# A change to a kernel

A Trainium2 kernel in raw Bass. Each change is traced through the code before it is run; then its result is given, and at the end why.

## The inputs

From the reference program:

~~~python
D_MODEL = 1024
BATCH = 1
SEQ = 1024
DEPTH = 1
CHUNK = 64
NORM_EPS = 1e-6
NEG_INF = -1e30
SWA_HEADS = 8
SWA_KV_HEADS = 2
SWA_HEAD_DIM = 64
SWA_WINDOW = 128
SWA_WINDOW_CHUNKS = SWA_WINDOW // CHUNK
DIFF_HEADS = 4
DIFF_HEAD_DIM = 64
DIFF_Q_BLOCK = 128
A_Q = SWA_HEADS * SWA_HEAD_DIM
A_KV = SWA_KV_HEADS * SWA_HEAD_DIM
B_QK = DIFF_HEADS * 2 * DIFF_HEAD_DIM
B_V = DIFF_HEADS * 2 * DIFF_HEAD_DIM
N_BRANCHES = 2
GATE_W = N_BRANCHES * D_MODEL
SPLIT_WIDTHS = (A_Q, A_KV, A_KV, B_QK, B_QK, B_V, GATE_W)
IN_WIDTH = sum(SPLIT_WIDTHS)
PEER_HEADS = 8
PEER_N_KEYS = 128
PEER_EXPERTS = PEER_N_KEYS * PEER_N_KEYS
PEER_QUERY_DIM = 256
PEER_HALF = PEER_QUERY_DIM // 2
PEER_TOPK = 16
PEER_TOKEN_BLOCK = 128
kernel_name = "hybrid_swa_sink_diffattn_peer_block"
_drawn_inputs = setup_inputs
def setup_inputs(seed: int = 0) -> dict:
    key = jax.random.key(seed)
    ks = jax.random.split(key, 18)
    D = D_MODEL
    nrm = lambda k, shape, s: jax.random.normal(k, shape, jnp.float32) * s
    return {
        "x": nrm(ks[0], (BATCH, SEQ, D), 1.0),
        "norm_mix_g": 1.0 + nrm(ks[1], (DEPTH, D), 0.02),
        "w_in": nrm(ks[2], (DEPTH, D, IN_WIDTH), D ** -0.5),
        "gate_bias": nrm(ks[3], (DEPTH, GATE_W), 0.1),
        "sinks": nrm(ks[4], (DEPTH, SWA_HEADS), 0.5),
        "diff_lambda": nrm(ks[5], (DEPTH, 4, DIFF_HEAD_DIM), 0.1),
        "diff_subln_g": 1.0 + nrm(ks[6], (DEPTH, 2 * DIFF_HEAD_DIM), 0.02),
        "w_up_a": nrm(ks[7], (DEPTH, A_Q, D), A_Q ** -0.5),
        "w_up_b": nrm(ks[8], (DEPTH, B_V, D), B_V ** -0.5),
        "w_out": nrm(ks[9], (DEPTH, D, D), D ** -0.5),
        "norm_ffn_g": 1.0 + nrm(ks[10], (DEPTH, D), 0.02),
        "peer_wq": nrm(ks[11], (DEPTH, D, PEER_HEADS * PEER_QUERY_DIM), D ** -0.5),
        "peer_subkeys": nrm(ks[12], (DEPTH, PEER_HEADS, 2, PEER_N_KEYS, PEER_HALF), PEER_HALF ** -0.5),
        "peer_u": nrm(ks[13], (DEPTH, PEER_EXPERTS, D), D ** -0.5),
        "peer_v": nrm(ks[14], (DEPTH, PEER_EXPERTS, D), PEER_HEADS ** -0.5),
        "norm_final_g": 1.0 + nrm(ks[15], (D,), 0.02),
    }
def setup_inputs(seed=0):
    import zlib
    import numpy as np
    out = dict(_drawn_inputs(seed))
    spreads = {}
    factors = {'sinks': 6.239, 'diff_subln_g': 3.192, 'norm_final_g': 8.196, 'norm_ffn_g': 3.649}
    for name, (base, spread) in spreads.items():
        noise = np.random.default_rng([zlib.crc32(name.encode()), seed]).standard_normal(out[name].shape)
        drawn = base * np.exp(spread * noise) if base else spread * noise
        out[name] = __import__('jax').numpy.asarray(drawn.astype(out[name].dtype))
    for name, factor in factors.items():
        out[name] = (out[name] * factor).astype(out[name].dtype)
    return out
~~~

## The kernel

This version passes the check below. Parts that the changes do not touch are left out, as marked.

~~~python
import numpy as np
import concourse.bass as bass
from concourse import mybir
from concourse.alu_op_type import AluOpType as ALU
F32 = mybir.dt.float32
F32R = mybir.dt.float32r
BF16 = mybir.dt.bfloat16
U32 = mybir.dt.uint32
ACT = mybir.ActivationFunctionType
AX = mybir.AxisListType
ds = bass.ds
P = 128
D = 1024
T = 1024
KT = D // P
TT = T // P
HALF = 512
# ... lines 18 to 21 left out
WC = 256
SWA_HEADS, DIFF_HEADS = 8, 4
LAMBDA_INIT = 0.2
PH, NK, TOPK = 8, 128, 16
# ... lines 26 to 48 left out
        at = C_DIFF + h * 1024
        c[:, at:at + 1024] = np.where(k // CHUNK <= q // CHUNK, -8 * slope * np.abs(q - k), -8e30)
    return c
class Space:
    def __init__(self, nc):
        self.nc, self.n, self.sems = nc, 0, []
        self.base = 16512
        self.banks = nc.alloc_psum_tensor("banks", [P, 8, 512], F32)
    def at(self, name, kb, shape, dtype=F32):
        self.n += 1
        return self.nc.alloc_sbuf_tensor_at(f"{name}_{self.n}", shape, dtype, offset=self.base + int(kb * 1024))
    def sem(self, name):
        self.n += 1
        self.sems.append(self.nc.alloc_semaphore(f"{name}_{self.n}"))
        return self.sems[-1]
    def recycle(self):
        self.nc.clear_and_free_semaphores(self.sems)
        self.nc.all_engine_barrier()
        self.sems = []
def f32(ap):
    return ap.bitcast(F32)
# ... lines 70 to 72 left out
def norm_transpose(nc, sp, ident, src, gain, hi, lo, kb):
    xr = sp.at("norm_x", kb, [P, 2, D])
    xs = sp.at("norm_scaled", kb + 8, [P, 2, D])
    gb = sp.at("norm_gain", kb + 16, [P, D])
    junk = sp.at("norm_squares", kb + 20, [P, D])
    small = sp.at("norm_small", 206, [P, 8])
    bank = sp.banks
    x_in = [sp.sem("x_in0"), sp.sem("x_in1")]
    gain_in, eps_set, sumsq, std, rstd = (sp.sem(s) for s in ("gain_in", "eps_set", "sumsq", "std", "rstd"))
    scaled, turned, hi_done, lo_done = (
        sp.sem(s) for s in ("scaled", "turned", "hi_done", "lo_done"))
    rows = src.rearrange("(t p) d -> t p d", p=P)
    ss, sd, rs, eps = small[:, 0:2], small[:, 2:4], small[:, 4:6], small[:, 6:7]
    with nc.Block() as block:
        @block.sync
        def _(eng):
            eng.dma_start(gb[:, :], gain[0].partition_broadcast(P)).then_inc(gain_in, 16)
            with eng.Fori(0, TT // 2) as i:
                for u in range(2):
                    eng.wait_ge(scaled, 2 * i + u + 1)
                    eng.dma_start(xr[:, u, :], rows[2 * i + u, :, :]).then_inc(x_in[u], 16)
# ... lines 94 to 145 left out
        def _(eng):
            with eng.Fori(0, TT // 2) as i:
                for u in range(2):
                    eng.wait_ge(scaled, 2 * i + u + 3)
                    for b in range(2):
                        eng.wait_ge(lo_done, 4 * i + 2 * u + b + 1)
                        for k in range(4):
                            last = nc.tensor.transpose(bank[:, 2 * u + b, k * P:(k + 1) * P],
                                                       xs[:, u, (4 * b + k) * P:(4 * b + k + 1) * P], ident)
                        last.then_inc(turned, 1)
def three_pass(nc, out, ah, al, bh, bl, first, last):
    nc.tensor.matmul(out, ah, bh, start=first, stop=False)
    nc.tensor.matmul(out, ah, bl, start=False, stop=False)
    return nc.tensor.matmul(out, al, bh, start=False, stop=last)
def project(nc, sp, xh, xl, kb, loop_pairs, loop_cols, loop_dst, rest):
# ... lines 161 to 163 left out
    bank = sp.banks
    w_in = [sp.sem("w_in0"), sp.sem("w_in1")]
    hi_done, split, job, free_act, free_dve = (
        sp.sem(s) for s in ("w_hi_done", "w_split", "job", "bank_free_act", "bank_free_dve"))
    n_loop = 2 * loop_pairs
    arrived, count = {}, [16 * loop_pairs] * 2
    for r, (_, sources, _) in enumerate(rest):
# ... lines 171 to 179 left out
    with nc.Block() as block:
        @block.sync
        def _(eng):
            with eng.Fori(0, loop_pairs) as i:
                for u in range(2):
                    eng.wait_ge(split, 2 * i + u + 1)
                    eng.dma_start(raw[u][:, :, :], loop_cols(2 * i + u)).then_inc(w_in[u], 16)
            for r, (_, sources, _) in enumerate(rest):
                c = n_loop + r
                eng.wait_ge(split, c + 1)
                for at, src in sources:
                    eng.dma_start(raw[c % 2][:, :, at:at + src.shape[2]], src).then_inc(w_in[c % 2], 16)
# ... lines 192 to 249 left out
        def _(eng):
            eng.sem_inc(job, 8)
            def chunk(c, u, kind):
                eng.wait_ge(split, c + 3)
                for j in range(4):
                    eng.wait_ge(free_act if j < 2 else free_dve, 2 * c + j % 2 + 1)
                    for at, n, tile, half in pieces(kind, j):
                        for k in range(KT):
                            o = bank[:, 4 * u + j, at:at + n]
                            if half is None:
                                t = slice(tile * P, (tile + 1) * P)
                                cols = slice(0, WC) if kind == "V" else slice(P, WC)
# ... lines 262 to 274 left out
def attention(nc, sp, ident, table, qkT, va, vb, sinks, diff_lambda):
# ... lines 276 to 286 left out
    bank = sp.banks
# ... lines 288 to 299 left out
        sp.sem(n) for n in ("tables_in", "small_in", "lam_sum", "lam_exp", "lam_ready"))
    scored, masked, exped, weighed, turned, out_t, valued, out_o, dve = (
        sp.sem(n) for n in ("scored", "masked", "exped", "weighed", "turned", "wT_ready", "valued", "o_out", "dve"))
    def q_tile(kind, h):
        return (T_QA if kind == "swa" else T_QB) + h
    with nc.Block() as block:
        @block.sync
        def _(eng):
            eng.dma_start(tab[:, :], table[:, C_SWA:C_END]).then_inc(tables_in, 16)
            eng.dma_start(sink[:, :], sinks[0].partition_broadcast(P)).then_inc(small_in, 16)
            eng.dma_start(lp[:, :, :], diff_lambda[0].partition_broadcast(P)).then_inc(small_in, 16)
        @block.tensor
        def _(eng):
            def scores(n):
                kind, i, h, kts = items[n]
# ... lines 315 to 325 left out
            def turn(n):
                kind, i, h, kts = items[n]
# ... lines 328 to 334 left out
            def values(n):
                kind, i, h, kts = items[n]
# ... lines 337 to 361 left out
        def _(eng):
# ... lines 363 to 376 left out
            def mask(n):
                kind, i, h, kts = items[n]
# ... lines 379 to 395 left out
            def weigh(n):
                kind, i, h, kts = items[n]
# ... lines 398 to 414 left out
            def output(n):
                kind, i, h, _ = items[n]
# ... lines 417 to 428 left out
        def _(eng):
            eng.wait_ge(lam_sum, 2)
            nc.scalar.activation(lam[:, 2:4], lam[:, 0:2], ACT.Exp).then_inc(lam_exp, 1)
            def exps(n):
                kind, i, h, kts = items[n]
# ... lines 434 to 441 left out
            def out_turned(n):
                kind, i, h, kts = items[n]
# ... lines 444 to 453 left out
def finish_heads(nc, sp, oT, oh, ol, subln_g):
    sq = sp.at("head_squares", 160, [P, 4, T])
    sd = sp.at("head_std", 176, [P, 2, T])
    ones = sp.at("mean_matrix", 184, [P, P])
    g = sp.at("subln_gain", 184.5, [P, 2])
    eps = sp.at("head_eps", 184.75, [P, 1])
    bank = sp.banks
    g_in, made, squared, meaned, std, dve, hi_swa, hi_diff = (
        sp.sem(n) for n in ("g_in", "const_set", "squared", "meaned", "std", "dve", "hi_swa", "hi_diff"))
# ... lines 463 to 465 left out
        def _(eng):
            with nc.allow_non_contiguous_dma(reason="128 gains, one to a partition"):
                eng.dma_start(g[:, 0:1], subln_g.rearrange("o d -> d o")).then_inc(g_in, 16)
        @block.scalar
        def _(eng):
            for h in range(4):
                nc.scalar.activation(sq[:, h, :], oT[:, T_QB + h, :], ACT.Square).then_inc(squared, 1)
            eng.wait_ge(made, 2)
            for h in range(4):
                eng.wait_ge(meaned, h + 1)
                if h >= 2:
                    eng.wait_ge(dve, 4 * (h - 1) + 1)
                nc.scalar.activation(sd[:, h % 2, :], pair[h], ACT.Sqrt, bias=eps[:, 0:1]).then_inc(std, 1)
            for h in range(4):
                nc.scalar.activation(oh[:, h, :], oT[:, T_QA + h, :], ACT.Copy).then_inc(hi_swa, 1)
# ... lines 481 to 503 left out
        def _(eng):
            eng.wait_ge(made, 1)
            for h in range(4):
                eng.wait_ge(squared, h + 1)
                for b in range(2):
                    last = nc.tensor.matmul(bank[:, 2 * h + b, :], ones[:, :], sq[:, h, b * 512:(b + 1) * 512],
                                            start=True, stop=True)
                last.then_inc(meaned, 1)
def gate_and_up(nc, sp, xh, xl, oh, ol, mT, w_in, gate_bias, w_up_a, w_up_b):
# ... lines 513 to 517 left out
    bank = sp.banks
# ... lines 519 to 522 left out
    loaded = [sp.sem(f"loaded{s}") for s in range(3)]
    hi_done = [sp.sem(f"hi_done{s}") for s in range(3)]
    split = [sp.sem(f"split{s}") for s in range(3)]
# ... lines 526 to 528 left out
    with nc.Block() as block:
        @block.sync
        def _(eng):
            with nc.allow_non_contiguous_dma(reason="2048 biases, one to a partition"):
                eng.dma_start(bias[:, :], gate_bias.rearrange("o (t p) -> p (o t)", p=P)).then_inc(bias_in, 16)
            with eng.Fori(0, KT) as j:
                for s in range(2):
                    eng.wait_ge(split[s], j + 1)
                    eng.dma_start(raw[s][:, :, :], w_in3[:, :, ds(GL + s * D + j * P, P)]).then_inc(loaded[s], 16)
                eng.wait_ge(split[2], j + 1)
                for a in (1, 0):
                    eng.dma_start(raw[2][a * HD:(a + 1) * HD, 0:4, :], ua[a, :, :, ds(j * P, P)]).then_inc(loaded[2], 16)
                eng.dma_start(raw[2][:, 4:8, :], ub[:, :, ds(j * P, P)]).then_inc(loaded[2], 16)
        @block.scalar
        def _(eng):
            eng.wait_ge(bias_in, 16)
            with eng.Fori(0, KT) as j:
                for s in range(3):
                    eng.wait_ge(loaded[s], (16 if s < 2 else 48) * (j + 1))
                    eng.wait_ge(multiplied[s], j + 1)
                    nc.scalar.activation(wh[s][:, :, :], raw[s][:, :, :], ACT.Copy).then_inc(hi_done[s], 1)
                eng.wait_ge(sig_free, j + 1)
                for s in range(2):
                    eng.wait_ge(multiplied[s], j + 2)
                    nc.scalar.activation(sg[s][:, :], pair[s], ACT.Sigmoid,
                                         bias=bias[:, ds(8 * s + j, 1)]).then_inc(squashed[s], 1)
        @block.vector
        def _(eng):
            for s in range(3):
                eng.sem_inc(split[s], 1)
            eng.sem_inc(sig_free, 1)
            with eng.Fori(0, KT) as j:
                for s in range(3):
                    eng.wait_ge(hi_done[s], j + 1)
                    nc.vector.tensor_tensor(wl[s][:, :, :], raw[s][:, :, :], f32(wh[s][:, :, :]),
                                            ALU.subtract).then_inc(split[s], 1)
                eng.wait_ge(multiplied[2], j + 2)
                for s in range(2):
                    eng.wait_ge(squashed[s], j + 1)
                    nc.vector.tensor_tensor(sg[s][:, :], sg[s][:, :], pair[2 + s], ALU.mult).then_inc(mixed, 1)
# ... lines 569 to 572 left out
        def _(eng):
            for s in range(3):
                eng.sem_inc(multiplied[s], 1)
            with eng.Fori(0, KT) as j:
                for s in range(2):
                    eng.wait_ge(split[s], j + 2)
# ... lines 579 to 586 left out
                eng.wait_ge(split[2], j + 2)
# ... lines 588 to 594 left out
def mix_out(nc, sp, mT, x, w_out, x1):
# ... lines 596 to 602 left out
    bank = sp.banks
    pair = [bank[:, 2 * u:2 * u + 2, :].rearrange("p b c -> p (b c)") for u in range(2)]
    wo = w_out.rearrange("(k p) c -> p k c", p=P)
    xt = x.rearrange("(t p) d -> t p d", p=P)
    x1t = x1.rearrange("(t p) d -> t p d", p=P)
    w_in = [sp.sem("wo_in0"), sp.sem("wo_in1")]
    x_in = [sp.sem("x_in0"), sp.sem("x_in1")]
    stored = [sp.sem("stored0"), sp.sem("stored1")]
    w_hi, w_lo, m_hi, m_lo, multiplied, added, y_free = (
        sp.sem(n) for n in ("w_hi", "w_lo", "m_hi", "m_lo", "multiplied", "added", "y_free"))
    NC = D // WC
    with nc.Block() as block:
        @block.sync
        def _(eng):
            for c in range(NC):
                if c >= 2:
                    eng.wait_ge(w_lo, c - 1)
                eng.dma_start(raw[c % 2][:, :, :], wo[:, :, c * WC:(c + 1) * WC]).then_inc(w_in[c % 2], 16)
            with eng.Fori(0, TT // 2) as i:
                for u in range(2):
                    eng.wait_ge(added, 2 * i + u + 1)
                    eng.dma_start(xr[u][:, :], xt[2 * i + u, :, :]).then_inc(x_in[u], 16)
        @block.gpsimd
        def _(eng):
            eng.sem_inc(y_free, 2)
            with eng.Fori(0, TT // 2) as i:
                for u in range(2):
                    eng.wait_ge(added, 2 * i + u + 3)
                    eng.dma_start(x1t[2 * i + u, :, :], y[u][:, :]).then_inc(stored[u], 16)
                    eng.wait_ge(stored[u], 16 * i + 16)
                    eng.sem_inc(y_free, 1)
        @block.scalar
        def _(eng):
            for c in range(NC):
                eng.wait_ge(w_in[c % 2], 16 * (c // 2) + 16)
                nc.scalar.activation(wh[:, :, c * WC:(c + 1) * WC], raw[c % 2][:, :, :], ACT.Copy).then_inc(w_hi, 1)
            with eng.Fori(0, TT // 2) as i:
                for u in range(2):
                    eng.wait_ge(multiplied, 2 * i + u + 1)
                    nc.scalar.activation(mh[u][:, :, :], mT[:, :, ds((2 * i + u) * P, P)], ACT.Copy).then_inc(m_hi, 1)
        @block.vector
        def _(eng):
            eng.sem_inc(added, 2)
            for c in range(NC):
                eng.wait_ge(w_hi, c + 1)
                at = (slice(None), slice(None), slice(c * WC, (c + 1) * WC))
                nc.vector.tensor_tensor(wl[at], raw[c % 2][:, :, :], f32(wh[at]), ALU.subtract).then_inc(w_lo, 1)
            def split(t, u):
                eng.wait_ge(m_hi, t + 1)
                nc.vector.tensor_tensor(ml[u][:, :, :], mT[:, :, ds(t * P, P)], f32(mh[u][:, :, :]),
                                        ALU.subtract).then_inc(m_lo, 1)
# ... lines 654 to 684 left out
def turn_subkeys(nc, sp, ident, subkeys, skT):
    raw = sp.at("subkeys", 128, [P, HP, P])
    bank = sp.banks
    key_in, turned = sp.sem("key_in"), sp.sem("turned")
    with nc.Block() as block:
        @block.sync
        def _(eng):
            eng.dma_start(raw[:, :, :], subkeys.rearrange("h q n d -> n (h q) d")).then_inc(key_in, 16)
        @block.tensor
        def _(eng):
            eng.wait_ge(key_in, 16)
            for hp in range(HP):
                last = nc.tensor.transpose(bank[:, hp // 4, (hp % 4) * P:(hp % 4 + 1) * P], raw[:, hp, :], ident)
            last.then_inc(turned, 1)
        @block.scalar
        def _(eng):
            eng.wait_ge(turned, 1)
            nc.scalar.activation(skT[:, :, :], bank[:, 0:4, :].rearrange("p b (q n) -> p (b q) n", n=P), ACT.Copy)
def select_experts(nc, sp, ident, qT, skT, picks, table, kb):
# ... lines 704 to 708 left out
    hot = sp.at("rank_match", kb + 40, [P, PH, TOPK, TOPK])
# ... lines 710 to 720 left out
    bank = sp.banks
    iota_in, q_here, scored, s_here, exp_in, exped, found_all, turned, picked, dve = (
        sp.sem(n) for n in ("iota_in", "q_here", "scored", "s_here", "exp_in", "exped", "found_all", "turned",
                            "picked", "dve"))
    s_free, steady = sp.sem("s_free"), sp.sem("steady")
    LINKS = 24
    with nc.Block() as block:
        @block.sync
        def _(eng):
            eng.dma_start(iota16[:, :], table[:, C_IOTA16:C_IOTA16 + TOPK]).then_inc(iota_in, 16)
        @block.gpsimd
        def _(eng):
            with eng.Fori(0, TT) as t:
                eng.wait_ge(scored, t + 1)
                nc.gpsimd.tensor_copy(qs[:, :, :], qT[:, :, ds(t * P, P)]).then_inc(q_here, 1)
        @block.tensor
        def _(eng):
            eng.sem_inc(scored, 1)
            with eng.Fori(0, TT) as t:
# ... lines 740 to 749 left out
                last.then_inc(turned, 1)
        @block.scalar
        def _(eng):
            eng.sem_inc(s_here, 1)
            eng.sem_inc(picked, 1)
            with eng.Fori(0, TT) as t:
                eng.wait_ge(scored, t + 2)
                eng.wait_ge(s_free, t + 1)
                nc.scalar.activation(s[:, :, :], bank[:, 0:4, :].rearrange("p b (q n) -> p (b q) n", n=NK),
                                     ACT.Copy).then_inc(s_here, 1)
                eng.wait_ge(exp_in, t + 1)
                nc.scalar.activation(e[:, :, :], e[:, :, :], ACT.Exp).then_inc(exped, 1)
                eng.wait_ge(turned, t + 1)
                nc.scalar.activation(picks[:, :, ds(t * P, P)],
                                     bank[:, 4, 0:3 * P].rearrange("p (m t) -> p m t", m=3),
                                     ACT.Copy).then_inc(picked, 1)
        @block.vector
        def _(eng):
            eng.sem_inc(s_free, 1)
            eng.wait_ge(iota_in, 16)
            with eng.Fori(0, TT) as t:
# ... lines 771 to 805 left out
                nc.vector.tensor_tensor(e[:, :, :], best[:, :, :], rep(best[:, :, 0], 2, TOPK),
                                        ALU.subtract).then_inc(exp_in, 1)
# ... lines 808 to 811 left out
                f = top_f[:, :, :].rearrange("p (h q) k -> p h q k", q=2)
                for q in range(2):
                    link(nc.vector.tensor_tensor(
                        hot[:, :, :, :].rearrange("p h k r -> p (h k) r"),
                        rep(rank_f[:, q, :, :].rearrange("p h k -> p (h k)"), 2, TOPK),
                        rep(iota16[:, :], 1, PH * TOPK), ALU.is_equal))
                    link(nc.vector.tensor_tensor(hot[:, :, :, :], hot[:, :, :, :],
                                                 rep(f[:, :, q, :], 2, TOPK), ALU.mult))
                    link(nc.vector.tensor_reduce(found[:, q, :], hot[:, :, :, :].rearrange("p h k r -> p (h k) r"),
                                                 axis=AX.X, op=ALU.add))
                eng.wait_ge(exped, t + 1)
                link(nc.vector.tensor_reduce(norm[:, 0, :], e[:, :, :], axis=AX.X, op=ALU.add))
                link(nc.vector.reciprocal(norm[:, 1, :], norm[:, 0, :]))
                nc.vector.tensor_tensor(found[:, 2, :].rearrange("p (h k) -> p h k", h=PH), e[:, :, :],
                                        rep(norm[:, 1, :], 2, TOPK), ALU.mult).then_inc(found_all, 1)
                eng.wait_ge(turned, t + 1)
# ... lines 828 to 834 stand in the diff
    iota = sp.at("iota_each", kb + 10, [P, NK, B], BF16)
    iota_f = sp.at("iota", kb + 12, [P, NK])
    rest = sp.at("weight_rest", kb + 12.5, [P, T])
    first = [sp.at("first_hot", kb + 12.5 + 2 * z, [P, NK, B], BF16) for z in range(2)]
# ... lines 839 to 861 stand in the diff
            def link(ins):
                n[0] += 1
                ins.then_inc(split, 1)
                eng.wait_ge(split, n[0])
            nc.vector.tensor_copy(keys[:, :, :], picks[:, 0:2, :])
            link(nc.vector.tensor_copy(part[:, 0, :], picks[:, 2, :]))
            link(nc.vector.tensor_tensor(rest[:, :], picks[:, 2, :], part[:, 0, :], ALU.subtract))
            link(nc.vector.tensor_copy(part[:, 1, :], rest[:, :]))
            link(nc.vector.tensor_tensor(rest[:, :], rest[:, :], part[:, 1, :], ALU.subtract))
            link(nc.vector.tensor_copy(part[:, 2, :], rest[:, :]))
            eng.wait_ge(iota_in, 16)
            link(nc.vector.tensor_copy(iota[:, :, :], rep(iota_f[:, :], 2, B)))
            def match(m, z):
                nc.vector.tensor_tensor(second[z][:, :, :], iota[:, :, :], rep(keys[:, 1, ds(m * B, B)], 1, NK),
                                        ALU.is_equal).then_inc(matched, 1)
            def body(i, last):
                for z in range(2):
                    m = 2 * i + z
                    eng.wait_ge(used, m + 1)
                    nc.vector.tensor_tensor(first[z][:, :, :], iota[:, :, :], rep(keys[:, 0, ds(m * B, B)], 1, NK),
                                            ALU.is_equal).then_inc(hot, 1)
                    if not (last and z == 1):
                        eng.wait_ge(weighed, 3 * m + 3)
                        match(m + 1, 1 - z)
                    eng.wait_ge(matched, m + 1)
                    for w in range(3):
                        nc.vector.tensor_tensor(scaled[z][w][:, :, :], second[z][:, :, :],
                                                rep(part[:, w, ds(m * B, B)], 1, NK), ALU.mult).then_inc(weighed, 1)
            eng.sem_inc(weighed, 3)
# ... lines 891 to 895 left out
        def _(eng):
            eng.sem_inc(used, 2)
            with eng.Fori(0, T // (2 * B)) as i:
                for z in range(2):
                    m = 2 * i + z
                    eng.wait_ge(hot, m + 1)
                    eng.wait_ge(weighed, 3 * m + 6)
                    eng.wait_ge(out, m + 1)
                    for t in range(B):
                        o = bank[:, 2 * z + t // 4, (t % 4) * P:(t % 4 + 1) * P]
                        for w in range(3):
                            last = nc.tensor.matmul(o, scaled[z][w][:, :, t], first[z][:, :, t],
                                                    start=w == 0, stop=w == 2)
                    last.then_inc(used, 1)
        @block.scalar
        def _(eng):
            eng.sem_inc(out, 2)
            for u in range(2):
                eng.sem_inc(stored[u], 16)
            with eng.Fori(0, TT // 2) as i:
                for u in range(2):
                    eng.wait_ge(stored[u], 16 * i + 16)
                    with eng.Fori(0, TURNS // 2) as h:
                        for z in range(2):
                            eng.wait_ge(used, (2 * i + u) * TURNS + 2 * h + z + 3)
# ... lines 921 to 953 stand in the diff
            body(i, False, False)
        body(TURNS - 1, False, True)
# ... lines 956 to 976 stand in the diff
            def turn(n, e, value, wait_bank=True):
                eng.wait_ge(u_in[e], value)
                if wait_bank:
                    eng.wait_ge(ulo, n)
# ... lines 981 to 1001 stand in the diff
                        for x in range(2):
                            y = 2 * b + x
                            last = three_pass(nc, o, ah[y][:, t], al[y][:, t], vh[y][:, cols], vl[y][:, cols],
                                              x == 0, x == 1)
                    last.then_inc(summed, 1)
            turn(0, 0, 16, False)
            def body(i, first, last):
                for s in range(TURN):
# ... lines 1010 to 1027 stand in the diff
                for s in range(TURN):
# ... lines 1029 to 1044 stand in the diff
            def body(i, first, last):
# ... lines 1046 to 1094 stand in the diff
            eng.wait_ge(eps_set, 1)
            nc.scalar.activation(sd, ss, ACT.Sqrt, bias=eps, scale=1.0 / D).then_inc(std, 1)
        @block.vector
        def _(eng):
            nc.vector.memset(eps, EPS).then_inc(eps_set, 1)
            eng.wait_ge(gain_in, 16)
# ... lines 1101 to 1132 stand in the diff
    id_in = sp.sem("ident_in")
    with nc.Block() as block:
        @block.sync
        def _(eng):
            eng.dma_start(ident, table[:, C_ID:C_ID + P]).then_inc(id_in, 16)
            eng.wait_ge(id_in, 16)
    xh = sp.at("xnT_hi", 0, [P, KT, T], F32R)
    xl = sp.at("xnT_lo", 32, [P, KT, T], F32R)
    norm_transpose(nc, sp, ident, x2, norm_mix_g, xh, xl, 136)
    qkT = sp.at("qkT", 64, [P, 13, T])
    va = sp.at("v_window", 116, [P, TT, P])
    vb = sp.at("v_diff", 120, [P, TT, 4 * P])
    wi = w_in[0].rearrange("(k p) c -> p k c", p=P)
    def tile_half(base, c, j):
        at = ds(base + 2 * c + j // 2, 1)
        return qkT[:, at, (j % 2) * HALF:(j % 2 + 1) * HALF].rearrange("p o t -> p (o t)")
    rest = []
# ... lines 1150 to 1157 left out
                     lambda j, c=c: vb[:, 2 * j:2 * j + 2, c * WC:(c + 1) * WC]))
    project(nc, sp, xh, xl, 136, 2, lambda c: wi[:, :, ds(QB + c * WC, WC)],
            lambda c, j: tile_half(T_QB, c, j), rest)
    attention(nc, sp, ident, table, qkT, va, vb, sinks, diff_lambda)
    oh = sp.at("o_hi", 96, [P, 8, T], F32R)
    ol = sp.at("o_lo", 128, [P, 8, T], F32R)
    finish_heads(nc, sp, qkT, oh, ol, diff_subln_g)
    mT = sp.at("mergedT", 64, [P, KT, T])
    gate_and_up(nc, sp, xh, xl, oh, ol, mT, w_in[0], gate_bias, w_up_a[0], w_up_b[0])
    mix_out(nc, sp, mT, x2, w_out[0], x1)
    sp.recycle()
    xh = sp.at("xn2T_hi", 0, [P, KT, T], F32R)
    xl = sp.at("xn2T_lo", 32, [P, KT, T], F32R)
    norm_transpose(nc, sp, ident, x1, norm_ffn_g, xh, xl, 136)
    qT = sp.at("peer_qT", 64, [P, HP, T])
    wq = peer_wq[0].rearrange("(k p) c -> p k c", p=P)
    def q_half(c, j):
# ... lines 1175 to 1193 stand in the diff
    import concourse.bacc as bacc
    from concourse.bass_utils import run_bass_kernel_spmd
    nc = bacc.Bacc("TRN2", target_bir_lowering=False, num_devices=1)
    arrays = {"table_dram": constant_table()}
    arrays.update((f"{n}_dram", np.ascontiguousarray(inputs[n])) for n in _INPUTS)
    aps = [nc.dram_tensor(n, a.shape, F32, kind="ExternalInput").ap() for n, a in arrays.items()]
    out = nc.dram_tensor("out_dram", (1, T, D), F32, kind="ExternalOutput").ap()
    block_kernel(nc, *aps, out)
    r = run_bass_kernel_spmd(nc, [arrays], core_ids=[0])
    return r.results[0]["out_dram"]
~~~

## The check

Each version is built for the chip and then run in the instruction-level simulator with its race detector on. The run must end, and the outputs must be finite and agree with the reference within bounds. A version can fail by a data race, a semaphore race, a deadlock, NaN or inf, wrong values, a read of memory that it has not written, or a refusal by the build. The simulator fills memory that was never written with NaN and refuses most reads of bytes that still belong to an earlier tile. The race detector takes semaphore waits and drains, with what follows from them, as order. Queue order serves between TensorE's matmuls and transposes, except in the row-tile case below; on another engine it does not order a compute instruction's write after an earlier compute instruction's read, whatever the distance. It also counts as data races, when nothing orders them, two engines on one PSUM bank and 32-partition quadrant, reads included; two matmuls from different row tiles of one tiling mode into one bank and quadrant; and two Pool instructions in which different Q7 cores both read or both write the same 16 partitions, the cores being counted from each operand's start partition. A wait on an engine's compute instruction covers its earlier compute instructions. Most reads of SBUF or PSUM bytes last written under another tensor's name are refused, padding included.

## Change 1, to the kernel above

~~~diff
--- before.py
+++ after.py
@@ -828,7 +828,7 @@
                 assert n[0] <= LINKS, n[0]
                 if n[0] < LINKS:
                     eng.sem_inc(dve, LINKS - n[0])
-def expert_weights(nc, sp, picks, table, gd, kb):
+def expert_weights(nc, sp, picks, table, gd, kb, kb_stage, xl, parked, late):
     B = 8
     keys = sp.at("pick_keys", kb, [P, 2, T], BF16)
     part = sp.at("weight_parts", kb + 4, [P, 3, T], BF16)
@@ -839,23 +839,31 @@
     second = [sp.at("second_hot", kb + 16.5 + 2 * z, [P, NK, B], BF16) for z in range(2)]
     scaled = [[sp.at("second_scaled", kb + 20.5 + 6 * z + 2 * m, [P, NK, B], BF16) for m in range(3)]
               for z in range(2)]
-    stage = [sp.at("weights_stage", 64 + 64 * u, [P, NK, P]) for u in range(2)]
+    stage = [sp.at("weights_stage", kb_stage + 64 * u, [P, NK, P]) for u in range(2)]
     bank = sp.banks
-    iota_in, split, hot, matched, weighed, used, out = (
-        sp.sem(n) for n in ("iota_in", "split", "hot", "second_matched", "weighed", "hot_used", "g_out"))
+    iota_in, fetched, split, hot, matched, weighed, used, out = (
+        sp.sem(n) for n in ("iota_in", "fetched", "split", "hot", "second_matched", "weighed", "hot_used", "g_out"))
     stored = [sp.sem("stored0"), sp.sem("stored1")]
     TURNS = P // B
     with nc.Block() as block:
         @block.sync
         def _(eng):
             eng.dma_start(iota_f[:, :], table[:, C_IOTA:C_IOTA + NK]).then_inc(iota_in, 16)
-            with eng.Fori(0, TT // 2) as i:
+            def store(t, u, a0=0, a1=NK):
+                return eng.dma_start(gd[a0:a1, :, ds(t * P, P)].rearrange("a b t -> b a t"), stage[u][:, a0:a1, :])
+            with eng.Fori(0, TT // 2 - 1) as i:
                 for u in range(2):
                     eng.wait_ge(out, (2 * i + u + 1) * TURNS + 2)
-                    eng.dma_start(gd[:, :, ds((2 * i + u) * P, P)].rearrange("a b t -> b a t"),
-                                  stage[u][:, :, :]).then_inc(stored[u], 16)
-            for u in range(2):
-                eng.wait_ge(stored[u], 16 * (TT // 2) + 16)
+                    store(2 * i + u, u).then_inc(stored[u], 16)
+            eng.wait_ge(out, (TT - 1) * TURNS + 2)
+            store(TT - 2, 0).then_inc(stored[0], 16)
+            eng.wait_ge(stored[0], 16 * (TT // 2) + 16)
+            eng.dma_start(f32(xl[:, :, :]), parked).then_inc(fetched, 16)
+            eng.wait_ge(out, TT * TURNS + 2)
+            store(TT - 1, 1, 0, 4).then_inc(late[0], 16)
+            store(TT - 1, 1, 4, NK).then_inc(late[1], 16)
+            eng.wait_ge(stored[1], 16 * (TT // 2))
+            eng.wait_ge(fetched, 16)
         @block.vector
         def _(eng):
             n = [0]
@@ -921,33 +929,33 @@
                             nc.scalar.activation(stage[u][:, :, ds((2 * h + z) * B, B)],
                                                  bank[:, 2 * z:2 * z + 2, :].rearrange("p q (t a) -> p a (q t)", t=4),
                                                  ACT.Copy).then_inc(out, 1)
-def experts(nc, sp, ident, xh, xl, half, x1, gd, u_w, v_w, g_final, out):
-    acc = sp.at("acc", 64, [P, 4, D])
-    ur = [sp.at("u_raw", 96 + 4 * e, [P, D]) for e in range(2)]
-    uh = [sp.at("uT_hi", 104 + 4 * e, [P, KT, P], F32R) for e in range(2)]
-    ul = [sp.at("uT_lo", 112 + 4 * e, [P, KT, P], F32R) for e in range(2)]
-    vr = [sp.at("v_raw", 120 + 4 * e, [P, D]) for e in range(2)]
-    vh = [sp.at("v_hi", 128 + 4 * b, [P, D], F32R) for b in range(4)]
-    vl = [sp.at("v_lo", 144 + 4 * b, [P, D], F32R) for b in range(4)]
-    ah = [sp.at("a_hi", 160 + 2 * b, [P, HALF], F32R) for b in range(4)]
-    al = [sp.at("a_lo", 168 + 2 * b, [P, HALF], F32R) for b in range(4)]
-    gt = [sp.at("g_tile", 176 + 2 * e, [P, HALF]) for e in range(2)]
-    hg = [sp.at("gelu", 180 + 2 * e, [P, HALF]) for e in range(2)]
-    gb = sp.at("final_gain", 184, [P, D])
-    junk = sp.at("final_squares", 104, [P, 4, D])
-    small = sp.at("final_small", 206, [P, 16])
+def experts(nc, sp, ident, xh, xl, late, x1, gd, u_w, v_w, g_final, out):
+    ur = [sp.at("u_raw", 32 + 4 * e, [P, D]) for e in range(2)]
+    uh = [sp.at("uT_hi", 40 + 4 * e, [P, KT, P], F32R) for e in range(2)]
+    ul = [sp.at("uT_lo", 48 + 4 * e, [P, KT, P], F32R) for e in range(2)]
+    gt = [sp.at("g_tile", 56 + 4 * e, [P, T]) for e in range(2)]
+    gb = sp.at("final_gain", 64, [P, D])
+    ah = [sp.at("a_hi", 109 + 4 * b, [P, T], F32R) for b in range(4)]
+    al = [sp.at("a_lo", 125 + 4 * b, [P, T], F32R) for b in range(4)]
+    a_raw = [sp.at("a_raw", 125 + 4 * b, [P, T]) for b in range(4)]
+    acc = sp.at("acc", 141, [P, TT, D])
+    vh = [sp.at("v_hi", 173 + 4 * b, [P, D], F32R) for b in range(4)]
+    vl = [sp.at("v_lo", 189 + 4 * b, [P, D], F32R) for b in range(4)]
+    vr = [sp.at("v_raw", 189 + 4 * b, [P, D]) for b in range(4)]
+    junk = sp.at("final_squares", 0, [P, TT, D])
+    small = sp.at("final_small", 206, [P, 32])
     bank = sp.banks
     t_ps = bank[:, 0:2, :].rearrange("p b (k e) -> p (b k) e", e=P)
     o_ps = [bank[:, 4 + 2 * z:6 + 2 * z, :].rearrange("p b c -> p (b c)") for z in range(2)]
     S = sp.sem
     u_in, v_in, g_in = ([S(f"{n}{e}") for e in range(2)] for n in ("u_in", "v_in", "g_in"))
-    acc_in, turned, uhi, ulo, hidden, gelued, weighed, ahi, alo, vhi, vlo, summed, flushed = (
-        S(n) for n in ("acc_in", "turned", "u_hi", "u_lo", "hidden", "gelued", "weighed", "a_hi", "a_lo",
+    acc_in, gain_in, turned, uhi, ulo, hidden, gelued, weighed, ahi, alo, vhi, vlo, summed, flushed = (
+        S(n) for n in ("acc_in", "gain_in", "turned", "u_hi", "u_lo", "hidden", "gelued", "weighed", "a_hi", "a_lo",
                        "v_hi", "v_lo", "summed", "flushed"))
     STEPS, TURN = E_TILES, 4
     TURNS = STEPS // TURN
-    xt = x1.rearrange("(h t p) d -> h p t d", t=4, p=P)[half]
-    ot = out.rearrange("(h t p) d -> h p t d", t=4, p=P)[half]
+    xt = x1.rearrange("(t p) d -> p t d", p=P)
+    ot = out.rearrange("(t p) d -> p t d", p=P)
     def turns(eng, body):
         body(0, True, False)
         with eng.Fori(1, TURNS - 1) as i:
@@ -956,21 +964,38 @@
     with nc.Block() as block:
         @block.sync
         def _(eng):
+            def load_u(n, e):
+                eng.dma_start(ur[e][:, :], u_w[ds(n * P, P), :]).then_inc(u_in[e], 16)
+            def load_g(n, e):
+                eng.dma_start(gt[e][:, :], gd[ds(n, 1), :, :].rearrange("o b t -> b (o t)")).then_inc(g_in[e], 16)
+            def load_v(n, s):
+                eng.dma_start(vr[s][:, :], v_w[ds(n * P, P), :]).then_inc(v_in[s % 2], 16)
+            load_u(0, 0)
+            load_u(1, 1)
+            eng.wait_ge(late[0], 16)
+            load_g(0, 0)
+            load_g(1, 1)
+            eng.wait_ge(turned, 1)
+            load_u(2, 0)
+            eng.wait_ge(late[1], 16)
+            for n in range(2):
+                load_v(n, n)
             eng.dma_start(acc[:, :, :], xt).then_inc(acc_in, 16)
+            eng.dma_start(gb[:, :], g_final.partition_broadcast(P)).then_inc(gain_in, 16)
             def body(i, first, last):
-                steps = [4 * i + s if isinstance(i, int) else eng.snap(4 * i + s) for s in range(TURN)]
-                for s, n in enumerate(steps):
-                    e = s % 2
-                    if not (first and s < 2):
-                        eng.wait_ge(turned, n - 1)
-                    eng.dma_start(ur[e][:, :], u_w[ds(n * P, P), :]).then_inc(u_in[e], 16)
-                    if not (first and s < 2):
-                        eng.wait_ge(vlo, n - 1)
-                    eng.dma_start(vr[e][:, :], v_w[ds(n * P, P), :]).then_inc(v_in[e], 16)
-                    if not (first and s < 2):
-                        eng.wait_ge(weighed, n - 1)
-                    eng.dma_start(gt[e][:, :], gd[ds(n, 1), :, half * HALF:(half + 1) * HALF]
-                                  .rearrange("o b t -> b (o t)")).then_inc(g_in[e], 16)
+                steps = [4 * i + s if isinstance(i, int) else eng.snap(4 * i + s) for s in range(TURN + 2)]
+                for s in range(TURN):
+                    n, e = steps[s], s % 2
+                    if not (last and s >= 2) and not (first and s == 0):
+                        eng.wait_ge(turned, n + 1)
+                        load_u(steps[s + 2], e)
+                    if first and s < 2:
+                        continue
+                    eng.wait_ge(weighed, 2 * n - 2)
+                    load_g(n, e)
+                    if not first:
+                        eng.wait_ge(summed, 4 * (n - e) - 8)
+                    load_v(n, s)
             turns(eng, body)
         @block.tensor
         def _(eng):
@@ -981,21 +1006,23 @@
                 for k in range(KT):
                     last = nc.tensor.transpose(t_ps[:, k, :], ur[e][:, k * P:(k + 1) * P], ident)
                 last.then_inc(turned, 1)
-            def hide(n, e, free):
-                eng.wait_ge(ulo, n + 1)
+            def hide(n, e, h, free):
+                if h == 0:
+                    eng.wait_ge(ulo, n + 1)
                 if free:
-                    eng.wait_ge(gelued, n - 1)
+                    eng.wait_ge(gelued, 2 * n + h - 1)
                 for k in range(KT):
-                    last = three_pass(nc, bank[:, 2 + e, :], uh[e][:, k, :], ul[e][:, k, :],
-                                      xh[:, k, :], xl[:, k, :], k == 0, k == KT - 1)
+                    last = three_pass(nc, bank[:, 2 + h, :], uh[e][:, k, :], ul[e][:, k, :],
+                                      xh[:, k, h * HALF:(h + 1) * HALF], xl[:, k, h * HALF:(h + 1) * HALF],
+                                      k == 0, k == KT - 1)
                 last.then_inc(hidden, 1)
-            def sum_up(m, b, part, free):
+            def sum_up(m, n, b, part, free):
                 if part == 0:
-                    eng.wait_ge(alo, m)
-                    eng.wait_ge(vlo, m)
+                    eng.wait_ge(alo, 2 * n)
+                    eng.wait_ge(vlo, n)
                 for z in range(2):
                     if free:
-                        eng.wait_ge(flushed, 2 * (m - 3) + z + 1)
+                        eng.wait_ge(flushed, 2 * (m - 5) + z + 1)
                     t = slice((2 * part + z) * P, (2 * part + z + 1) * P)
                     for c in range(2):
                         o, cols = bank[:, 4 + 2 * z + c, :], slice(c * 512, (c + 1) * 512)
@@ -1010,18 +1037,19 @@
                     n, e = 4 * i + s, s % 2
                     if not (last and s == TURN - 1):
                         turn(n + 1, 1 - e, 16 * (2 * i + (s + 1) // 2) + 16)
-                    hide(n, e, not (first and s < 2))
-                    if not (first and s < 2):
-                        sum_up(n, (s // 2 + 1) % 2, e, not (first and s == 2))
+                    for h in range(2):
+                        hide(n, e, h, not (first and s == 0))
+                        if not (first and s < 2):
+                            sum_up(2 * n + h, n, (s // 2 + 1) % 2, 2 * e + h, not (first and s == 2 and h == 0))
             turns(eng, body)
-            for part in range(2):
-                sum_up(STEPS + part, 1, part, True)
+            for part in range(4):
+                sum_up(2 * STEPS + part, STEPS, 1, part, True)
         @block.scalar
         def _(eng):
             def u_hi(n, e, free):
                 eng.wait_ge(turned, n + 1)
                 if free:
-                    eng.wait_ge(hidden, n - 1)
+                    eng.wait_ge(hidden, 2 * n - 2)
                 nc.scalar.activation(uh[e][:, :, :], t_ps, ACT.Copy).then_inc(uhi, 1)
             u_hi(0, 0, False)
             def body(i, first, last):
@@ -1029,16 +1057,16 @@
                     n, e = 4 * i + s, s % 2
                     if not (last and s == TURN - 1):
                         u_hi(n + 1, 1 - e, not (first and s < 1))
+                    if not first:
+                        eng.wait_ge(summed, 4 * (n - e) - 8)
+                    for h in range(2):
+                        cols = slice(h * HALF, (h + 1) * HALF)
+                        eng.wait_ge(hidden, 2 * n + h + 1)
+                        nc.scalar.activation(a_raw[s][:, cols], bank[:, 2 + h, :], ACT.Gelu).then_inc(gelued, 1)
+                        eng.wait_ge(weighed, 2 * n + h + 1)
+                        nc.scalar.activation(ah[s][:, cols], a_raw[s][:, cols], ACT.Copy).then_inc(ahi, 1)
                     eng.wait_ge(v_in[e], 16 * (2 * i + s // 2) + 16)
-                    if not first:
-                        eng.wait_ge(summed, 2 * (n - e) - 4)
-                    nc.scalar.activation(vh[s][:, :], vr[e][:, :], ACT.Copy).then_inc(vhi, 1)
-                    eng.wait_ge(hidden, n + 1)
-                    if not (first and s < 2):
-                        eng.wait_ge(alo, n - 1)
-                    nc.scalar.activation(hg[e][:, :], bank[:, 2 + e, :], ACT.Gelu).then_inc(gelued, 1)
-                    eng.wait_ge(weighed, n + 1)
-                    nc.scalar.activation(ah[s][:, :], hg[e][:, :], ACT.Copy).then_inc(ahi, 1)
+                    nc.scalar.activation(vh[s][:, :], vr[s][:, :], ACT.Copy).then_inc(vhi, 1)
             turns(eng, body)
         @block.gpsimd
         def _(eng):
@@ -1046,49 +1074,55 @@
                 for s in range(TURN):
                     n, e = 4 * i + s, s % 2
                     eng.wait_ge(vhi, n + 1)
-                    nc.gpsimd.tensor_tensor(vl[s][:, :], vr[e][:, :], f32(vh[s][:, :]), ALU.subtract).then_inc(vlo, 1)
+                    nc.gpsimd.tensor_tensor(vl[s][:, :], vr[s][:, :], f32(vh[s][:, :]),
+                                            ALU.subtract).then_inc(vlo, 1)
             turns(eng, body)
         @block.vector
         def _(eng):
-            eng.wait_ge(acc_in, 16)
             def u_lo(n, e):
                 eng.wait_ge(uhi, n + 1)
                 nc.vector.tensor_tensor(ul[e][:, :, :], t_ps, f32(uh[e][:, :, :]), ALU.subtract).then_inc(ulo, 1)
             def flush(m, part):
                 for z in range(2):
-                    eng.wait_ge(summed, 2 * (m - 2) + z + 1)
+                    eng.wait_ge(summed, 2 * (m - 4) + z + 1)
                     t = 2 * part + z
                     nc.vector.tensor_tensor(acc[:, t, :], acc[:, t, :], o_ps[z], ALU.add).then_inc(flushed, 1)
             u_lo(0, 0)
             def body(i, first, last):
                 for s in range(TURN):
                     n, e = 4 * i + s, s % 2
+                    if first and s == 2:
+                        eng.wait_ge(acc_in, 16)
                     if not (last and s == TURN - 1):
                         u_lo(n + 1, 1 - e)
-                    eng.wait_ge(gelued, n + 1)
-                    eng.wait_ge(g_in[e], 16 * (2 * i + s // 2) + 16)
-                    nc.vector.tensor_tensor(hg[e][:, :], hg[e][:, :], gt[e][:, :], ALU.mult).then_inc(weighed, 1)
-                    eng.wait_ge(ahi, n + 1)
-                    nc.vector.tensor_tensor(al[s][:, :], hg[e][:, :], f32(ah[s][:, :]), ALU.subtract).then_inc(alo, 1)
-                    if not (first and s < 2):
-                        flush(n, e)
+                    for h in range(2):
+                        cols = slice(h * HALF, (h + 1) * HALF)
+                        eng.wait_ge(gelued, 2 * n + h + 1)
+                        if h == 0:
+                            eng.wait_ge(g_in[e], 16 * (2 * i + s // 2) + 16)
+                        nc.vector.tensor_tensor(a_raw[s][:, cols], a_raw[s][:, cols], gt[e][:, cols],
+                                                ALU.mult).then_inc(weighed, 1)
+                        eng.wait_ge(ahi, 2 * n + h + 1)
+                        nc.vector.tensor_tensor(al[s][:, cols], a_raw[s][:, cols], f32(ah[s][:, cols]),
+                                                ALU.subtract).then_inc(alo, 1)
+                        if not (first and s < 2):
+                            flush(2 * n + h, 2 * e + h)
             turns(eng, body)
-            for part in range(2):
-                flush(STEPS + part, part)
-    gain_in, eps_set, sumsq, std, rstd, done, stored = (
-        S(n) for n in ("gain_in", "eps_set", "sumsq", "std", "rstd", "normed", "stored"))
-    ss, sd, rs, eps = small[:, 0:4], small[:, 4:8], small[:, 8:12], small[:, 12:13]
+            for part in range(4):
+                flush(2 * STEPS + part, part)
+    eps_set, sumsq, std, rstd, done, stored = (
+        S(n) for n in ("eps_set", "sumsq", "std", "rstd", "normed", "stored"))
+    ss, sd, rs, eps = small[:, 0:TT], small[:, TT:2 * TT], small[:, 2 * TT:3 * TT], small[:, 3 * TT:3 * TT + 1]
     with nc.Block() as block:
         @block.sync
         def _(eng):
-            eng.dma_start(gb[:, :], g_final.partition_broadcast(P)).then_inc(gain_in, 16)
-            for t in range(4):
+            for t in range(TT):
                 eng.wait_ge(done, t + 1)
                 eng.dma_start(ot[:, t, :], acc[:, t, :]).then_inc(stored, 16)
-            eng.wait_ge(stored, 64)
+            eng.wait_ge(stored, 16 * TT)
         @block.scalar
         def _(eng):
-            for t in range(4):
+            for t in range(TT):
                 last = nc.scalar.activation(junk[:, t, :], acc[:, t, :], ACT.Square, accum_out=ss[:, t:t + 1])
             last.then_inc(sumsq, 1)
             eng.wait_ge(sumsq, 1)
@@ -1101,32 +1135,22 @@
             eng.wait_ge(std, 1)
             nc.vector.reciprocal(rs, sd).then_inc(rstd, 1)
             eng.wait_ge(rstd, 1)
-            for t in range(4):
+            for t in range(TT):
                 nc.vector.scalar_tensor_tensor(out=acc[:, t, :], in0=acc[:, t, :], scalar=rs[:, t:t + 1],
                                                in1=gb[:, :], op0=ALU.mult, op1=ALU.mult).then_inc(done, 1)
-def park_tokens(nc, sp, xh, xl, park):
+def park_tokens(nc, sp, xl, park):
     stored = sp.sem("parked")
     with nc.Block() as block:
         @block.sync
         def _(eng):
-            for half in range(2):
-                for m, x in enumerate((xh, xl)):
-                    eng.dma_start(park[half, m], f32(x[:, :, half * HALF:(half + 1) * HALF])).then_inc(stored, 16)
-            eng.wait_ge(stored, 64)
-def fetch_tokens(nc, sp, xh, xl, parked):
-    loaded = sp.sem("fetched")
-    with nc.Block() as block:
-        @block.sync
-        def _(eng):
-            for m, x in enumerate((xh, xl)):
-                eng.dma_start(f32(x[:, :, :]), parked[m]).then_inc(loaded, 16)
-            eng.wait_ge(loaded, 32)
+            eng.dma_start(park, f32(xl[:, :, :])).then_inc(stored, 16)
+            eng.wait_ge(stored, 16)
 def block_kernel(nc, table, x, norm_mix_g, w_in, gate_bias, sinks, diff_lambda, diff_subln_g, w_up_a, w_up_b,
                  w_out, norm_ffn_g, peer_wq, peer_subkeys, peer_u, peer_v, norm_final_g, out):
     sp = Space(nc)
     x1 = nc.dram_tensor("x_after_mixing", [T, D], F32, kind="Internal").ap()
     gd = nc.dram_tensor("expert_weights", [NK, NK, T], F32, kind="Internal").ap()
-    park = nc.dram_tensor("parked_tokens", [2, 2, P, KT, HALF], F32, kind="Internal").ap()
+    park = nc.dram_tensor("parked_tokens", [P, KT, T], F32, kind="Internal").ap()
     x2, out2 = x[0], out[0]
     ident_t = sp.at("ident", 207, [P, P])
     ident = ident_t[:, :]
@@ -1175,19 +1199,17 @@
         at = ds(2 * c + j // 2, 1)
         return qT[:, at, (j % 2) * HALF:(j % 2 + 1) * HALF].rearrange("p o t -> p (o t)")
     project(nc, sp, xh, xl, 128, HP * P // WC // 2, lambda c: wq[:, :, ds(c * WC, WC)], q_half, [])
-    park_tokens(nc, sp, xh, xl, park)
+    park_tokens(nc, sp, xl, park)
     skT = sp.at("subkeysT", 136, [P, HP, P])
     turn_subkeys(nc, sp, ident, peer_subkeys[0], skT)
-    picks = sp.at("picks", 0, [P, 3, T])
+    picks = sp.at("picks", 32, [P, 3, T])
     select_experts(nc, sp, ident, qT, skT, picks, table, 144)
-    expert_weights(nc, sp, picks, table, gd, 12)
     sp.recycle()
-    xh = sp.at("half_hi", 0, [P, KT, HALF], F32R)
-    xl = sp.at("half_lo", 16, [P, KT, HALF], F32R)
-    for half in range(2):
-        fetch_tokens(nc, sp, xh, xl, park[half])
-        experts(nc, sp, ident, xh, xl, half, x1, gd, peer_u[0], peer_v[0], norm_final_g, out2)
-        sp.recycle()
+    xl = sp.at("xn2T_lo_again", 77, [P, KT, T], F32R)
+    late = [sp.sem("g_late_first"), sp.sem("g_late_rest")]
+    expert_weights(nc, sp, picks, table, gd, 44, 77, xl, park, late)
+    experts(nc, sp, ident, xh, xl, late, x1, gd, peer_u[0], peer_v[0], norm_final_g, out2)
+    sp.recycle()
 _INPUTS = ["x", "norm_mix_g", "w_in", "gate_bias", "sinks", "diff_lambda", "diff_subln_g", "w_up_a", "w_up_b",
            "w_out", "norm_ffn_g", "peer_wq", "peer_subkeys", "peer_u", "peer_v", "norm_final_g"]
 def kernel(**inputs):
~~~

### Trace

1. Hunks in order.
 - `expert_weights` gains `kb_stage, xl, parked, late`. `stage` moves to 77 and 141. The last stores are peeled: tile 6, then tile 7 in two parts on `late[0]`, `late[1]`. The `xl` fetch uses `fetched`.
 - `experts` handles all 1024 tokens: a new SBUF map, `a_raw` over `al`, `vr` over `vl`, four `vr` slots, `gain_in` moved.
 - The sync queue has a new prologue and order; `v_in[s % 2]` serves four slots.
 - Tensor: `hide` per half into banks 2 and 3, `sum_up` with four parts.
 - Scalar, Pool and Vector counts are doubled for halves.
 - The final norm covers 8 tiles. `park_tokens` keeps only `xl`; `fetch_tokens` goes. The driver moves `picks` to 32 and the recycle before `expert_weights`.

2. Space (KiB). In `expert_weights`: xh 0-32, picks 32-44, keys 44-48, parts 48-54, iota 54-56, `iota_f` 56-56.5, first 56.5-60.5, second 60.5-64.5, scaled 64.5-76.5, stage 77-141 and 141-205. In `experts`: ur 32-40, uh 40-48, ul 48-56, gt 56-64, gb 64-68, xl 77-109, ah 109-125, al/a_raw 125-141, acc 141-173, vh 173-189, vl/vr 189-205, small 206, ident 207-207.5. Only the two named aliases share bytes, besides `junk` over xh in the final block, where xh is dead. The top did not grow.

3. Are the aliases read under the right name? `a_raw` is written by Gelu, multiplied in place, then read while `al` is written over it; `sum_up` reads `al`. `vr` is loaded by DMA, read by the Copy and by Pool, which writes `vl` in place; the matmul reads `vl`. Each read follows a write under its own name.

4. The peeled stores. `stored[0]` starts at 16 and gets 3 + 1 stores: 16 + 64 = 80, and the wait is `16 * (TT // 2) + 16` = 80. `stored[1]` gets 16 + 48 = 64, and the wait is 64. The scalar waits at most 64. The fetch into 77-109 follows the 80, and no later stage write goes to slot 0, since `out` at 7 * 16 + 2 covers tiles 0 to 6. `fetched` is waited for before the block ends. This closes.

5. Late stores read 141-205 while `experts` starts. Who writes there? acc and vr are loaded after `eng.wait_ge(late[1], 16)`, with `late[0]` waited for earlier on the same queue; vh is written after `v_in`. `load_g(0)` and `load_g(1)` read gd rows 0 and 1, covered by `late[0]` for tile 7 and by the `stored` waits for the other tiles; later rows come after `late[1]`. Closed by those two waits.

6. u path. `load_u(2,0)` follows `turned` 1, `load_u(3,1)` follows 2, and n = 4 waits 5 for `load_u(6,0)`. `turn(n+1)` waits for `ulo` n+1, and `u_hi(n+1)` for `hidden` 2n, which is both halves of step n-1. On the last trip steps 126 and 127 load nothing more. The `u_in` increments are ordered: `load_u(2)` comes after `turned` 1, whose producer waited for `u_in[0]` 16.

7. PSUM banks 2 and 3. `hide(n,h)` waits for `gelued` 2n+h-1, the Gelu of (n-1,h). Banks 4-7: `sum_up` m waits for `flushed` 2(m-5)+z+1; m = 5 needs 1 and 2, set by flush 4. Flush m waits for `summed` 2(m-4)+z+1. The last m is 259: `summed` reaches 512, and the wait is 2 * 255 + 2 = 512. Tokens run to part 3, z 1, columns 896-1024. Closed.

8. Reuse of a and v slots. At n = 4, `summed` 4 * 4 - 8 = 8 covers steps 2 and 3, which read y = 0, 1 (b = 0). At n = 6 it is 16, covering steps 4 and 5 on y = 2, 3. `sum_up` part 0 at n = 2 waits for `alo` 4 and `vlo` 2; at the end for 256 and 128. Writes to ah, a_raw, vh and vr all follow `summed`.

9. Deadlock? Sync at n = 4 issues u 6 and g 4 before it waits for `summed` 8, which tensor step 3 makes from u 4, g 2, g 3, v 0 and v 1, all issued by then. Step 2's flush needs `acc_in`, issued before the body. n = 6 waits for `summed` 16 from step 5, whose loads are out. No cycle is found.

10. g path. `load_g(2,0)` waits for `weighed` 2, both halves of step 0, and Vector waited for `g_in[0]` 16 before the first of them. So `g_in` increments are ordered with its waits.

11. v path: is each `v_in` increment ordered after the previous wait on that semaphore? `load_v(0,0)` and `load_v(2,2)` both increment `v_in[0]`. The scalar's step 0 wait is `eng.wait_ge(v_in[e], 16 * (2 * i + s // 2) + 16)` = 16, and now stands after both halves' Gelu and `ah`. Before `load_v(2,2)` sync waits only for `turned` 3 and `weighed` 2; with `first` there is no `summed` wait. `turned` 3 comes from `turn(2)`, which needs `u_in` and `ulo` 2, hence `u_hi(1)` at the start of scalar step 0. `weighed` 2 needs the second Gelu of step 0. Both precede the scalar's `v_in[0]` wait, and neither needs v 0 to have landed.

12. So `load_v(2)` may be in flight while `load_v(0)` is incomplete, and `v_in[0] >= 16` can be met by some increments of each. The Trainium skill's page "DMA: Bandwidth & Descriptors" warns of exactly this: two DMAs in flight on one semaphore, where early completions of the later fill the count. The same queue does not put these two loads' increments in order. Scalar would then copy `vr[0]` before it had landed.

13. Does it recur? `load_v(3)` follows `weighed` 4 and `turned` 4; the latter needs `ulo` 3, so `u_hi(2)` at scalar step 1's start, before step 1's `v_in[1]` wait. Also not ordered after that wait. `load_v(4)` follows `summed` 8, which needs flush 6, thus `ahi` 7 in scalar step 3, after step 2's wait: ordered. `load_v(5)` has `weighed` 8, `turned` 6, `summed` 8, none after the end of scalar step 3, where `v_in[1]` 32 is waited for: unordered again. The odd steps repeat this.

14. The rest. The final norm's `small` uses 25 of 32 columns; `stored` reaches 128 = 16 * 8; `gain_in` is still waited for by Vector. Parking waits for 16 before `picks` overwrites 32-44. All close.

15. The fault met first is the wait on `v_in[0]` at 16, which increments of `load_v(0)` and of `load_v(2)` can both meet. The missing order holds on every schedule, though in simulated time the values may well be right. The possible stale read of `vr[0]` follows from the same place and ranks second. A semaphore race is forecast.

Verdict before the run: it fails with a semaphore race (chance of passing: 10 in 100).

### Result

The version failed with a semaphore race.

~~~text
SemaphoreRace: SP (I-6605) increments semaphore 114:v_in0_273 from 16 to 32 and is not ordered after Activation (I-8245)'s wait for it >= 16, which can be met by SP (I-6595) (incremented it to 16) and also by this update: on hardware the wait may pass after either.
~~~

## Trying a fix

Steps 11 and 12 found this fault. SP (I-6595) is `load_v(0, 0)` and SP (I-6605) is `load_v(2, 2)`, raising `v_in0_273` from 16 to 32; Activation (I-8245) is scalar step 0's wait for 16. Each `vr` slot needs its own semaphore, which also mends step 13's odd loads.

~~~diff
--- before.py
+++ after.py
@@ -949,9 +949,11 @@
     o_ps = [bank[:, 4 + 2 * z:6 + 2 * z, :].rearrange("p b c -> p (b c)") for z in range(2)]
     S = sp.sem
-    u_in, v_in, g_in = ([S(f"{n}{e}") for e in range(2)] for n in ("u_in", "v_in", "g_in"))
+    TURN = 4
+    u_in, g_in = ([S(f"{n}{e}") for e in range(2)] for n in ("u_in", "g_in"))
+    v_in = [S(f"v_in{s}") for s in range(TURN)]
     acc_in, gain_in, turned, uhi, ulo, hidden, gelued, weighed, ahi, alo, vhi, vlo, summed, flushed = (
         S(n) for n in ("acc_in", "gain_in", "turned", "u_hi", "u_lo", "hidden", "gelued", "weighed", "a_hi", "a_lo",
                        "v_hi", "v_lo", "summed", "flushed"))
-    STEPS, TURN = E_TILES, 4
+    STEPS = E_TILES
     TURNS = STEPS // TURN
     xt = x1.rearrange("(t p) d -> p t d", p=P)
@@ -970,5 +972,5 @@
                 eng.dma_start(gt[e][:, :], gd[ds(n, 1), :, :].rearrange("o b t -> b (o t)")).then_inc(g_in[e], 16)
             def load_v(n, s):
-                eng.dma_start(vr[s][:, :], v_w[ds(n * P, P), :]).then_inc(v_in[s % 2], 16)
+                eng.dma_start(vr[s][:, :], v_w[ds(n * P, P), :]).then_inc(v_in[s], 16)
             load_u(0, 0)
             load_u(1, 1)
@@ -1066,5 +1068,5 @@
                         eng.wait_ge(weighed, 2 * n + h + 1)
                         nc.scalar.activation(ah[s][:, cols], a_raw[s][:, cols], ACT.Copy).then_inc(ahi, 1)
-                    eng.wait_ge(v_in[e], 16 * (2 * i + s // 2) + 16)
+                    eng.wait_ge(v_in[s], 16 * i + 16)
                     nc.scalar.activation(vh[s][:, :], vr[s][:, :], ACT.Copy).then_inc(vhi, 1)
             turns(eng, body)
~~~

Each `v_in[s]` now gets one load a turn, matched by `16 * i + 16`. The next load into that slot waits for `summed`: 8 at n = 4 and 5 implies `vlo` 2, and 16 at n = 6 and 7 implies `vlo` 4. That puts it after the earlier `v_in` wait. Two more semaphores are allocated, and no SBUF bytes or new waits are added. A second fault hidden by this one remains the main risk, though the other rings recount cleanly. Chance of passing: 84 in 100.

The patched version passed the check.

The run confirms that one semaphore for each `vr` slot ends the `v_in` race and that no hidden fault shows; the patched version was not run on a chip. The patch cures the fault: two semaphores more, no wait added, the four slots and the overlap of loads kept. Moving `TURN = 4` upward only lets the list use it. The other printed load semaphores need no mending.

## Why change 1 failed

The deciding rule is the one the printed message shows: a wait must not be one that increments of either of two unordered DMAs can meet; against this the Trainium skill's page "DMA: Bandwidth & Descriptors" advises one semaphore for each slot in flight. Before the change, `eng.wait_ge(vlo, n - 1)` protected the reload of a two-slot `vr`, since that count follows `vhi` and so the scalar's `v_in` wait. A chip could be harmed: the page reports stale data when two DMAs in flight share a semaphore, and `vr[0]` could be copied before it lands.

The trace in hindsight. Steps 11 and 12 decided it. Step 13's recount holds: `load_v(5)` is unordered too, and `load_v(4)` is ordered. The possible stale read of `vr[0]` has the same root, and the patched version lacks it.

Step 2's "Only the two named aliases share bytes" is false. In `expert_weights`, `rest` at `kb + 12.5` also occupies 56.5 to 60.5, as `first` does, and stage 0 shares 77 to 109 with `xl`.

Step 9's list "from u 4, g 2, g 3, v 0 and v 1" omits v 2: `summed` 8 needs `ahi` 7, behind scalar step 2's wait. v 2 is issued before that, so the finding of no cycle stands.

Step 1's "Scalar, Pool and Vector counts are doubled for halves" is false for Pool: it still waits for `vhi` n + 1 and raises `vlo` once a step, and only its `vr` index changed.

The patched version's pass settles the doubts on space, deadlock and the peeled stores for the simulator.

To carry over. When a change adds buffer slots for DMA loads but keeps fewer semaphores, or drops the wait before a reload, check that each load's issue follows the consumer's previous wait on that same semaphore, or follows the increments which that wait counted, starting with the first turn where waits are skipped.
